# A change to a kernel

A Trainium2 kernel in raw Bass. Each change is traced through the code before it is run; then its result is given, and at the end why.

## The inputs

From the reference program:

~~~python
D_MODEL = 1024
BATCH = 1
SEQ = 256
DEPTH = 2
HEAD_DIM = 64
RMS_EPS = 1e-6
Q_BLOCK = 128
SPARSE_Q_BLOCK = 64
MLA_HEADS = 8
MLA_NOPE = 64
MLA_ROPE = 32
MLA_QK = MLA_NOPE + MLA_ROPE
MLA_V = 64
MLA_Q_RANK = 768
MLA_KV_RANK = 256
ROPE_THETA = 10000.0
MOBA_HEADS = 4
MOBA_BLOCK = 256
MOBA_TOPK = 3
DSA_HEADS = 4
IDX_HEADS = 16
IDX_DIM = 32
DSA_TOPK = 256
D_FF = -(-8 * D_MODEL // (3 * 256)) * 256
IN_WIDTHS = (MLA_Q_RANK, MLA_KV_RANK, MLA_ROPE,
             3 * MOBA_HEADS * HEAD_DIM, 3 * DSA_HEADS * HEAD_DIM,
             IDX_HEADS * IDX_DIM, IDX_DIM, IDX_HEADS, 3 * D_MODEL)
N_IN = sum(IN_WIDTHS)
kernel_name = "hybrid_mla_moba_dsa_gated_block"
_drawn_inputs = setup_inputs
def setup_inputs(seed: int = 0) -> dict:
    key = jax.random.key(seed)
    ks = iter(jax.random.split(key, 32))
    L, D = DEPTH, D_MODEL
    def w(shape, fan_in):
        return jax.random.normal(next(ks), shape, jnp.float32) * fan_in ** -0.5
    def gain(n):
        return 1.0 + 0.02 * jax.random.normal(next(ks), (L, n), jnp.float32)
    return {
        "x": jax.random.normal(next(ks), (BATCH, SEQ, D), jnp.float32),
        "c": jax.random.normal(next(ks), (BATCH, D), jnp.float32),
        "w_ada": w((L, D, 6 * D), D),
        "b_ada": 0.02 * jax.random.normal(next(ks), (L, 6 * D), jnp.float32),
        "norm1": gain(D),
        "w_in": w((L, D, N_IN), D),
        "g_cq": gain(MLA_Q_RANK),
        "w_uq": w((L, MLA_Q_RANK, MLA_HEADS * MLA_QK), MLA_Q_RANK),
        "g_ckv": gain(MLA_KV_RANK),
        "w_ukv": w((L, MLA_KV_RANK, MLA_HEADS * (MLA_NOPE + MLA_V)), MLA_KV_RANK),
        "qn_mla": gain(MLA_QK),
        "kn_mla": gain(MLA_QK),
        "qn_moba": gain(HEAD_DIM),
        "kn_moba": gain(HEAD_DIM),
        "qn_dsa": gain(HEAD_DIM),
        "kn_dsa": gain(HEAD_DIM),
        "w_br_a": w((L, MLA_HEADS * MLA_V, D), MLA_HEADS * MLA_V),
        "w_br_b": w((L, MOBA_HEADS * HEAD_DIM, D), MOBA_HEADS * HEAD_DIM),
        "w_br_c": w((L, DSA_HEADS * HEAD_DIM, D), DSA_HEADS * HEAD_DIM),
        "w_out": w((L, D, D), D),
        "norm2": gain(D),
        "w_gu": w((L, D, 2 * D_FF), D),
        "w_down": w((L, D_FF, D), D_FF),
    }
def setup_inputs(seed=0):
    import zlib
    import numpy as np
    out = dict(_drawn_inputs(seed))
    spreads = {}
    factors = {'g_cq': 8.0,
     'g_ckv': 7.176,
     'qn_mla': 8.0,
     'kn_mla': 8.0,
     'qn_moba': 8.0,
     'kn_moba': 7.447,
     'qn_dsa': 8.0,
     'kn_dsa': 8.0}
    for name, (base, spread) in spreads.items():
        noise = np.random.default_rng([zlib.crc32(name.encode()), seed]).standard_normal(out[name].shape)
        drawn = base * np.exp(spread * noise) if base else spread * noise
        out[name] = __import__('jax').numpy.asarray(drawn.astype(out[name].dtype))
    for name, factor in factors.items():
        out[name] = (out[name] * factor).astype(out[name].dtype)
    return out
~~~

## The kernel

This version passes the check below. Parts that the changes do not touch are left out, as marked.

~~~python
from contextlib import ExitStack
import numpy as np
import concourse.bass as bass
from concourse import mybir
from concourse.bass import ds
F32 = mybir.dt.float32
F32R = mybir.dt.float32r
ALU = mybir.AluOpType
ACT = mybir.ActivationFunctionType
AX_X = mybir.AxisListType.X
P = 128
D = 1024
T = 256
DEPTH = 2
KT = D // P
TT = T // P
# ... lines 17 to 19 left out
A_HEADS, A_NOPE, A_ROPE, A_QK, A_V = 8, 64, 32, 96, 64
Q_RANK, KV_RANK = 768, 256
B_HEADS = C_HEADS = 4
# ... lines 23 to 32 left out
C_G = C_IW + IDX_HEADS
C_BV = C_B + 2 * B_HEADS * HD
C_CV = C_C + 2 * C_HEADS * HD
RING = 3
SLAB = 2048
CHUNKS = 8
# ... lines 39 to 42 left out
S_UKV = S_UQ + 3
S_GATE1 = S_UKV + 1
S_BR = S_GATE1 + 10
S_OUT = S_BR + 4
S_FF = S_OUT + 4
FG = D_FF // 256
NS = S_FF + 3 * FG
# ... lines 50 to 57 left out
ROWS = 48 + 8 + 8 + 6 + 2 + 8
R_N1, R_N2, R_GQ, R_GKV, R_C = 48, 56, 64, 70, 72
K_ID = 0
# ... lines 61 to 66 left out
def constants():
    t = np.zeros((P, K_ALL), np.float32)
    t[:, K_ID:K_ID + P] = np.eye(P)
    for tok in range(TT):
        q = tok * P + np.arange(P)[:, None]
        k = np.arange(P * (tok + 1))[None, :]
        at = tok * P
        t[:, K_CM + at:K_CM + at + k.size] = np.where(k <= q, 0.0, NEG)
        t[:, K_ND + at:K_ND + at + k.size] = np.where(k <= q, -(q - k), NEG)
        half = A_ROPE // 2
# ... lines 77 to 87 left out
    def __init__(self, sem, per_layer, start=0):
        self.sem, self.per_layer, self.start = sem, per_layer, start
    def at(self, l, n):
        return l * self.per_layer + (n + self.start)
class Chain:
    def __init__(self, eng, event, l):
        self.eng, self.event, self.l, self.n = eng, event, l, 0
    def __call__(self, ins):
        ins.then_inc(self.event.sem, 1)
# ... lines 97 to 102 left out
def gate_slab_no(g):
    return S_GATE0 + g if g < 2 else S_GATE1 + g - 2
def gate_bank(g):
    return 4 + g if g < 2 else g % 3 if g < 6 else g % 2
def raw_level(s):
    two = [S_BR + 1, S_BR + 3] + [S_FF + k for k in range(NS - S_FF) if k < 4 or (k < 31 and k % 3 != 1)]
    return 16 * sum(2 if n in two else 1 for n in range(s % RING, s + 1, RING))
HEADS = [("b", h) for h in range(B_HEADS)] + [("a", h) for h in range(A_HEADS)] + [("c", h) for h in range(C_HEADS)]
# ... lines 111 to 119 stand in the diff
    with ExitStack() as ctx:
        def sb(name, shape, dt=F32):
            return ctx.enter_context(nc.sbuf_tensor(name, shape, dt))
        def event(name, per_layer, start=0):
# ... lines 124 to 127 left out
        x_t = sb("x_t", [P, KT, T])
        h_hi = sb("h_hi", [P, KT, T], F32R)
        h_lo = sb("h_lo", [P, KT, T], F32R)
        proj = sb("proj", [P, TT, C_G])
# ... lines 132 to 135 left out
        acc = sb("acc", [P, 3072])
# ... lines 137 to 143 left out
        rstd = sb("rstd", [P, T])
# ... lines 145 to 152 left out
        eps = small[:, 0:1]
# ... lines 154 to 162 left out
        ss16b = small[:, 64:80]
        qk_t = front[:, 0:16, :]
        pq_t = front[:, 16:20, :]
        own = front[:, 20:32, :].rearrange("p a b -> p (a b)")
# ... lines 167 to 173 stand in the diff
        iq_t = own[:, 2048:3072].rearrange("p (j t) -> p j t", j=4)
        ik_rep = rstd[:, :].rearrange("p (t m) -> p t m", t=TT)
        ada_raw = [front[:, 12 * i:12 * (i + 1), :].rearrange("p a b -> p (a b)") for i in range(2)]
        ada_pro = [qk_t[:, 0:8, :].rearrange("p a b -> p (a b)"), qk_t[:, 8:16, :].rearrange("p a b -> p (a b)"),
                   own[:, 0:2048]]
        vrows = proj[0:ROWS, 0, 2048:2048 + DEPTH * P].rearrange("r (l m) -> r l m", l=DEPTH)
        ident = konst[:, K_ID:K_ID + P]
        causal = konst[:, K_CM:K_CM + P + T]
        neg_dist = konst[:, K_ND:K_ND + P + T]
        k_nope = proj[:, :, 0:1024].rearrange("p t (h e) -> p t h e", h=A_HEADS)[:, :, :, 0:A_NOPE]
        silu_g = [proj[:, 0, 512 * i:512 * (i + 1)] for i in range(2)]
        glu = [proj[:, 1, 512 * i:512 * (i + 1)] for i in range(2)]
        yh, yl = y_hi[:, :, :].rearrange("p a b -> p (a b)"), y_lo[:, :, :].rearrange("p a b -> p (a b)")
        glu_hi = [yh[:, 512 * i:512 * (i + 1)] for i in range(2)]
# ... lines 188 to 193 stand in the diff
        def gate(g):
            if g < 6:
                at = [C_IQ, 1024, C_C][g // 2]
                return proj[:, g % 2, at:at + 512]
            return own[:, (g - 6) * 512:(g - 5) * 512]
        bank = [ctx.enter_context(nc.psum_tensor(f"bank{i}", [P, 512], F32)) for i in range(8)]
# ... lines 200 to 213 left out
        slab_used = event("slab_used", NS, RING)
# ... lines 215 to 222 left out
        hn_done = event("hn_done", 8)
        hhi_done = event("hhi_done", 16)
        hlo_done = event("hlo_done", 8)
# ... lines 226 to 252 left out
        gate_out = event("gate_out", 12)
# ... lines 254 to 267 left out
        p_tp = event("p_tp", NH)
        pt_out = event("pt_out", NH)
        pv_done = event("pv_done", NH)
        y_hi_done = event("y_hi_done", NH // 2)
        y_lo_done = event("y_lo_done", NH // 2)
# ... lines 273 to 281 left out
        dve_chain = event("dve_chain", DVE_LINKS)
# ... lines 283 to 396 left out
        def _(pe):
            pe.wait_ge(konst_in.sem, 16)
            pe.wait_ge(vrows_in.sem, 16 * 6 * DEPTH)
            for l in range(DEPTH):
                last = nc.tensor.transpose(bank[4][:, l * ROWS:(l + 1) * ROWS], vrows[:, l, :], ident[0:ROWS, 0:ROWS])
            last.then_inc(cols_tp.sem, 1)
            pe.wait_ge(x_in.sem, 16)
            for k in range(KT):
                for t in range(TT):
                    at = (k % 2) * T + t * P
                    last = nc.tensor.transpose(bank[k // 2][:, at:at + P], proj[:, t, k * P:(k + 1) * P], ident)
                if k % 2:
                    last.then_inc(x_tp.sem, 1)
            pe.wait_ge(ones_ok.sem, 1)
            pe.sem_inc(slab_used.sem, RING)
            def mod_columns(l, n, mods, used, between=None):
                pe.wait_ge(ada_used.sem, used)
                for j in range(6):
                    b, q = 6 + j // 4, 32 * (j % 4)
                    last = nc.tensor.matmul(bank[b][q:q + 32, :], ones[:, 0:32], acc[:, 512 * j:512 * (j + 1)],
                                            start=True, stop=True)
                last.then_inc(mod_rows.sem, 1)
# ... lines 419 to 423 left out
                for b in range(4):
                    last = nc.tensor.transpose(bank[7][:, 64 * b:64 * (b + 1)],
                                               mod_rows_sb[0:64, 512 + P * b:512 + P * (b + 1)], ident[0:64, 0:64])
                last.then_inc(mod_tp.sem, 1)
            mod_columns(0, 0, 2, KT)
            def slab(l, s0, step=0):
                pe.wait_ge(lo_ready.sem, lo_ready.at(l, step + (s0 + 1)))
# ... lines 431 to 434 left out
            def channel_slab(s0, tiles, first, final):
                slot = s0 % RING
                for o, col, offs, act_hi, act_lo, opens in tiles:
                    for n, off in enumerate(offs):
                        last = passes(o, None, None, w_hi[:, slot, off + col:off + col + P],
                                      w_lo[:, slot, off + col:off + col + P], act_hi[n], act_lo[n],
                                      first and opens and n == 0, final and n == len(offs) - 1)
                return last
            def norm_sums(l, which, b):
                for p in range(4):
                    pe.wait_ge(sq_done.sem, sq_done.at(l, 4 * which + p + 1))
                    for e in range(2):
                        last = nc.tensor.matmul(bank[b][:, 0:T], ones[:, :], norm_pair(p)[:, e * T:(e + 1) * T],
                                                start=(p == 0 and e == 0), stop=(p == 3 and e == 1))
                last.then_inc(ss_done.sem, 1)
            def chunks(l, i, which):
# ... lines 451 to 461 stand in the diff
                                o = bank[2 * cc + t][:, 0:CW]
                                nc.tensor.matmul(o, hh, wh, start=(k == 0), stop=False)
                                nc.tensor.matmul(o, hl, wh, start=False, stop=False)
                                last = nc.tensor.matmul(o, hh, wl, start=False, stop=(k == KT - 1))
                        last.then_inc(slab_used.sem, 1)
            def gate_slab(l, g, tiles=(0, 1)):
                s = gate_slab_no(g)
                slab(l, s)
                if g >= 5:
                    pe.wait_ge(gate_out.sem, gate_out.at(l, g - 2 if g < 8 else g - 1))
                hi, lo = [h_hi[:, k, :] for k in range(KT)], [h_lo[:, k, :] for k in range(KT)]
                last = channel_slab(s, [(bank[gate_bank(g)][:, m * T:(m + 1) * T], m * P, [256 * k for k in range(KT)],
                                         hi, lo, m == 0) for m in tiles], True, True)
                if 1 in tiles:
                    last.then_inc(slab_used.sem, 1)
            def token_slab(l, s, n_k, k0, width, n_chunk, cw, b0, first, final):
                slot = s % RING
                for t in range(TT):
                    for ch in range(n_chunk):
                        for kk in range(n_k):
# ... lines 482 to 487 left out
                            last = nc.tensor.matmul(o, a_hi, w_lo[:, slot, at:at + cw], start=False,
                                                    stop=(final and kk == n_k - 1))
                last.then_inc(slab_used.sem, 1)
            with pe.Fori(0, DEPTH) as l:
# ... lines 492 to 502 left out
                for t in range(TT):
                    last = nc.tensor.transpose(bank[6][:, t * P:(t + 1) * P], ik_rep[:, t, :], ident)
                last.then_inc(idx_tp.sem, 1)
                chunks(l, CHUNKS // 2 - 1, (1,))
                pe.wait_ge(chunk_out.sem, chunk_out.at(l, 2 * CHUNKS))
                for k in range(KT):
                    for t in range(TT):
                        at = (k % 2) * T + t * P
                        last = nc.tensor.transpose(bank[k // 2][:, at:at + P], proj[:, t, k * P:(k + 1) * P], ident)
# ... lines 512 to 534 left out
                for kind, base in ((0, C_C), (1, C_B)):
                    pe.wait_ge(pn_done.sem, pn_done.at(l, kind + 1))
                    for j in range(4):
                        for t in range(TT):
                            at = (j % 2) * T + t * P
                            last = nc.tensor.transpose(bank[4 + 2 * kind + j // 2][:, at:at + P],
                                                       proj[:, t, base + j * P:base + (j + 1) * P], ident)
                    last.then_inc(pair_tp.sem, 1)
# ... lines 543 to 547 left out
                for kind, src in ((0, q_a), (1, k_a)):
# ... lines 549 to 552 left out
                    for h in range(A_HEADS):
                        for t in range(TT):
                            at = (h % 2) * T + t * P
                            m = (t * A_HEADS + h) * A_QK
                            last = nc.tensor.transpose(bank[4 + h // 2][0:A_QK, at:at + P], src[:, m:m + A_QK], ident)
                    last.then_inc(mla_tp.sem, 1)
# ... lines 559 to 571 left out
                    nc.tensor.matmul(b[:, 0:P], q[:, 0:P], k[:, 0:P], start=True, stop=True)
                    nc.tensor.matmul(b[:, P:P + T], q[:, P:T], k[:, :], start=True, stop=True).then_inc(scored.sem, 1)
                def turn_p(n):
                    pe.wait_ge(p_ready.sem, p_ready.at(l, n + 1))
                    if n >= 2:
# ... lines 577 to 583 stand in the diff
                    at = {"a": P * h + A_NOPE, "b": C_BV + HD * h, "c": C_CV + HD * h}[kind]
                    pair = n // 2
                    if n % 2 == 0 and pair >= 2:
                        pe.wait_ge(y_lo_done.sem, y_lo_done.at(l, pair - 1))
                    pe.wait_ge(pt_out.sem, pt_out.at(l, n + 1))
                    r, y = HD * (n % 2), bank[2 + pair % 2]
                    nc.tensor.matmul(y[r:r + HD, 0:T], proj[:, 0, at:at + HD], pt_sb[n % 2][:, 0:T],
                                     start=True, stop=False, skip_group_check=True)
                    nc.tensor.matmul(y[r:r + HD, P:T], proj[:, 1, at:at + HD],
# ... lines 593 to 623 stand in the diff
                    pe.wait_ge(m_lo.sem, m_lo.at(l, 2 * kh + 2))
                    if o == 1:
# ... lines 626 to 645 stand in the diff
                    hi = [glu_hi[par][:, k * T:(k + 1) * T] for k in range(2)]
# ... lines 647 to 653 stand in the diff
                    for e in range(2):
                        gate_up(S_FFL + 3 * e, 6 * b, e, 2 * b + (e + 2))
                        down(S_FFL + 3 * e + 2, 6 * b, (e + 1) % 2, 2 * b + (e + 1))
                gate_up(S_FFE, 0, 0, FG - 1)
# ... lines 658 to 662 left out
            for t in range(TT):
                for k in range(KT):
                    last = nc.tensor.transpose(bank[2 * t + k // 4][:, (k % 4) * P:(k % 4 + 1) * P],
                                               x_t[:, k, t * P:(t + 1) * P], ident)
                    if k % 4 == 3:
                        last.then_inc(out_tp.sem, 1)
        @block.scalar
        def _(act):
            act.sem_inc(chunk_out.sem, 4)
            act.wait_ge(cols_tp.sem, 1)
            nc.scalar.activation(cols[:, :, :].rearrange("p l r -> p (l r)"), bank[4][:, 0:DEPTH * ROWS],
                                 ACT.Copy).then_inc(cols_ok.sem, 1)
            act.wait_ge(cols_ok.sem, 1)
            nc.scalar.activation(cond[:], cols[:, 0, R_C:R_C + KT], ACT.Silu).then_inc(cond_done.sem, 1)
            for b in range(4):
                act.wait_ge(x_tp.sem, b + 1)
                nc.scalar.activation(x_t[:, 2 * b:2 * b + 2, :].rearrange("p a t -> p (a t)"), bank[b][:, :],
                                     ACT.Copy).then_inc(x_done.sem, 2)
            def mod_rows_copy(l, n):
                act.wait_ge(mod_rows.sem, mod_rows.at(l, n))
                nc.scalar.activation(mod_rows_sb[:, 0:512], bank[6][:, :], ACT.Copy).then_inc(mod_rows_out.sem, 1)
# ... lines 684 to 686 left out
            def hi(l, s0):
                hi_loop(l, s0, 0)
            def hi_loop(l, s0, i):
                slot, n = s0 % RING, slab_words(s0)
                act.wait_ge(raw_in[slot].sem, raw_in[slot].at(l, i * (raw_level(s0 + 6) - raw_level(s0)) + raw_level(s0)))
                act.wait_ge(slab_used.sem, slab_used.at(l, 6 * i + (s0 + 1 - RING)))
                nc.scalar.activation(w_hi[:, slot, 0:n], raw[:, slot, 0:n], ACT.Copy).then_inc(hi_ready.sem, 1)
            def norm(l, which):
                for p in range(4):
                    act.wait_ge(x_done.sem, x_done.at(l, 2 * p + 2 + (8 if which else 0) - 8))
# ... lines 697 to 703 stand in the diff
                for p in range(4):
                    act.wait_ge(hn_done.sem, hn_done.at(l, 4 * which + p + 1))
                    for e in range(2):
                        k = 2 * p + e
                        nc.scalar.activation(h_hi[:, k, :], norm_pair(p)[:, e * T:(e + 1) * T], ACT.Identity,
                                             bias=shift[:, k:k + 1], scale=scale[:, k:k + 1]).then_inc(hhi_done.sem, 1)
            def chunks(l, i, which, loop):
                for cc in which:
                    for j in range(3):
                        s = 3 * cc + j + 2
                        hi_loop(l, s, i) if loop else hi(l, 6 * i + s)
                    act.wait_ge(slab_used.sem, slab_used.at(l, 6 * i + 3 * (cc + 1)))
                    for t in range(TT):
                        nc.scalar.activation(proj[:, t, ds((CHUNKS - 1 - cc) * CW - 2 * CW * i, CW)],
                                             bank[2 * cc + t][:, 0:CW], ACT.Copy).then_inc(chunk_out.sem, 1)
            def gate_act(l, g):
                s = gate_slab_no(g)
                act.wait_ge(slab_used.sem, slab_used.at(l, s + 1))
                nc.scalar.activation(gate(g), bank[gate_bank(g)][:, :], ACT.Tanh, scale=0.5).then_inc(gate_out.sem, 1)
            act.wait_ge(zeros_ok.sem, 3)
            with act.Fori(0, DEPTH) as l:
                link = Chain(act, act_chain, l)
# ... lines 726 to 732 left out
                for j in range(2):
                    nc.scalar.activation(iq_t[:, 2 * j:2 * j + 2, :].rearrange("p a t -> p (a t)"), bank[4 + j][:, :],
                                         ACT.Copy).then_inc(iqt_done.sem, 1)
                chunks(l, CHUNKS // 2 - 1, (1,), False)
                act.wait_ge(cq_tp.sem, cq_tp.at(l, 1))
                for k in range(KT):
                    nc.scalar.activation(y_hi[:, k, :], bank[k // 2][:, (k % 2) * T:(k % 2 + 1) * T], ACT.Copy,
                                         scale=pcol[:, R_GQ + k:R_GQ + k + 1]).then_inc(cq_hi.sem, 1)
# ... lines 741 to 758 left out
                for m, n in ((0, Q_RANK), (1, KV_RANK)):
                    nc.scalar.activation(ssc[:, 2 * m:2 * m + 2], ssc[:, 2 * m:2 * m + 2], ACT.Sqrt, bias=eps,
                                         scale=1.0 / n).then_inc(cq_std.sem, 1)
# ... lines 762 to 772 left out
                for t in range(TT):
                    for ch in range(2):
                        at = t * Q_RANK + 384 * ch
                        nc.scalar.activation(q_a[:, at:at + 384], bank[2 * t + ch][:, 0:384], ACT.Copy,
                                             scale=ssc[:, t:t + 1]).then_inc(uq_out.sem, 1)
                act.wait_ge(uq_out.sem, uq_out.at(l, 4))
                for h in range(IDX_HEADS):
# ... lines 780 to 782 left out
                    if h == IDX_HEADS // 2:
                        act.wait_ge(slab_used.sem, slab_used.at(l, S_UKV + 1))
                        for t in range(TT):
                            for ch in range(2):
                                nc.scalar.activation(proj[:, t, 512 * ch:512 * (ch + 1)], bank[2 * t + ch][:, :],
                                                     ACT.Copy, scale=ssc[:, 2 + t:3 + t]).then_inc(ukv_out.sem, 1)
# ... lines 789 to 793 left out
                for kind in range(2):
                    act.wait_ge(pair_tp.sem, pair_tp.at(l, kind + 1))
                    nc.scalar.activation(pq_t[:, 2 * kind:2 * kind + 2, :].rearrange("p a t -> p (a t)"),
                                         bank[4 + 2 * kind][:, :], ACT.Copy).then_inc(pq_out.sem, 1)
# ... lines 798 to 801 left out
                nc.scalar.activation(ss16, ss16, ACT.Sqrt, bias=eps, scale=1.0 / A_QK).then_inc(mstd_done.sem, 1)
# ... lines 803 to 806 left out
                nc.scalar.activation(ss16b, ss16b, ACT.Sqrt, bias=eps, scale=1.0 / A_QK).then_inc(mstd_done.sem, 1)
# ... lines 808 to 810 left out
                for kind in range(2):
                    act.wait_ge(mla_tp.sem, mla_tp.at(l, kind + 1))
                    for b in range(2):
                        m = A_HEADS * kind + 2 * b
                        nc.scalar.activation(qk_t[0:A_QK, m:m + 2, :].rearrange("p a t -> p (a t)"),
                                             bank[4 + b][0:A_QK, :], ACT.Copy).then_inc(mla_out_a.sem, 1)
                    if kind == 0:
                        gate_act(l, 6)
                        hi(l, S_GATE1 + 7)
                gate_act(l, 7)
                def expo(n):
                    kind, h = HEADS[n]
# ... lines 823 to 848 stand in the diff
                    for q in range(2):
                        act.wait_ge(m_done.sem, m_done.at(l, 2 * hf + q + 1))
                        k = 4 * hf + 2 * q
                        nc.scalar.activation(h_hi[:, k:k + 2, :].rearrange("p a t -> p (a t)"),
                                             merged(hf)[:, 512 * q:512 * (q + 1)], ACT.Copy, scale=0.5)\
                            .then_inc(m_hi.sem, 1)
                for s in range(S_OUT + 2, S_FF + 2):
                    hi(l, s)
                norm(l, 1)
                def silu_glu(s_last, step, par, i):
                    act.wait_ge(slab_used.sem, slab_used.at(l, step + (s_last + 1)))
                    nc.scalar.activation(silu_g[par], bank[4 + 2 * par][:, :], ACT.Silu).then_inc(silu_done.sem, 1)
                    act.wait_ge(glu_done.sem, glu_done.at(l, i + 1))
                    nc.scalar.activation(glu_hi[par], glu[par], ACT.Copy).then_inc(glu_hi_done.sem, 1)
# ... lines 863 to 884 left out
        def _(dve):
# ... lines 886 to 903 left out
            link = Chain(dve, dve_pro, 0)
            mod_get(0, 0, mod_a)
            def lo(l, s0, i=0):
                slot, n = s0 % RING, slab_words(s0)
                dve.wait_ge(hi_ready.sem, hi_ready.at(l, 6 * i + (s0 + 1)))
                nc.vector.tensor_tensor(w_lo[:, slot, 0:n], raw[:, slot, 0:n], w_hi[:, slot, 0:n], ALU.subtract)\
                    .then_inc(lo_ready.sem, 1)
            def coefficients(l, which, mod, c0, gain_row):
                link(nc.vector.scalar_tensor_tensor(out=mod[:, 16:24], in0=mod[:, 16:24], scalar=1.0,
                                                    in1=pcol[:, gain_row:gain_row + 8], op0=ALU.add, op1=ALU.mult))
                dve.sem_inc(coef_done.sem, 1)
            def norm(l, which):
                dve.wait_ge(std_done.sem, std_done.at(l, which + 1))
                link(nc.vector.reciprocal(rstd[:], rstd[:]))
                scale, shift = (mod_b[:, 16:24], mod_b[:, 8:16]) if which else (mod_a[:, 16:24], mod_a[:, 8:16])
                def times_rstd(p):
                    nc.vector.tensor_tensor(norm_pair(p).rearrange("p (a t) -> p a t", a=2), x_t[:, 2 * p:2 * p + 2, :],
# ... lines 921 to 938 stand in the diff
                dve.wait_ge(ada_used.sem, ada_used.at(l, before))
                nc.vector.tensor_copy(cond_now[:], cond[:, ds(2 * i, 2)]).then_inc(cond_ok.sem, 1)
                dve.wait_ge(cond_ok.sem, cond_ok.at(l, n))
            def ada_step(l, m, landed, e):
                dve.wait_ge(ada_in[e].sem, landed)
                dve.wait_ge(ada_used.sem, ada_used.at(l, m))
                nc.vector.scalar_tensor_tensor(out=acc[:], in0=ada_raw[e], scalar=cond_now[:, e:e + 1], in1=acc[:],
                                               op0=ALU.mult, op1=ALU.add).then_inc(ada_used.sem, 1)
            def chunk(l, i, cc):
# ... lines 948 to 950 left out
            with dve.Fori(0, DEPTH) as l:
                link = Chain(dve, dve_chain, l)
# ... lines 953 to 964 left out
                last = CHUNKS // 2 - 1
# ... lines 966 to 996 left out
                half = A_ROPE // 2
# ... lines 998 to 1010 left out
                def pair_norm(kind, base, ss, g0, fac):
# ... lines 1012 to 1015 left out
                    for m in range(2):
                        gm = gains[:, g0 + HD * m:g0 + HD * (m + 1)].unsqueeze(1).unsqueeze(1)\
                            .to_broadcast([P, TT, 4, HD])
                        ins = nc.vector.tensor_tensor(v[:, :, 4 * m:4 * m + 4, :], v[:, :, 4 * m:4 * m + 4, :], gm,
# ... lines 1020 to 1025 left out
                for h in range(IDX_HEADS):
# ... lines 1027 to 1029 left out
                    for t, (c0, c1) in enumerate(((0, P), (P, P + T))):
                        wt = proj[:, t, C_IW + h:C_IW + h + 1]
                        if h == 0:
                            ins = nc.vector.tensor_scalar(score[:, c0:c1], relu_b[h % 4][:, c0:c1], wt, None, ALU.mult)
                        else:
                            ins = nc.vector.scalar_tensor_tensor(out=score[:, c0:c1], in0=relu_b[h % 4][:, c0:c1],
# ... lines 1036 to 1102 left out
                for kind in range(2):
                    dve.wait_ge(mla_tp.sem, mla_tp.at(l, kind + 1))
                    for b in range(2, 4):
                        m = A_HEADS * kind + 2 * b
                        nc.vector.tensor_copy(qk_t[0:A_QK, m:m + 2, :].rearrange("p a t -> p (a t)"),
                                              bank[4 + b][0:A_QK, :]).then_inc(mla_out_d.sem, 1)
                    if kind == 0:
                        lo(l, S_GATE1 + 7)
                def scores_max(n):
                    kind, h = HEADS[n]
# ... lines 1113 to 1123 stand in the diff
                    nc.vector.tensor_scalar(negmax[n % 2], rowmax[n % 2], -slope, None, ALU.mult)\
                        .then_inc(maxed.sem, 1)
                def normalize(n):
# ... lines 1127 to 1147 stand in the diff
                    if n == 11:
# ... lines 1149 to 1155 stand in the diff
                    for q in range(2):
                        nc.vector.scalar_tensor_tensor(out=merged(hf)[:, 512 * q:512 * (q + 1)], in0=gate(2 * hf + q),
                                                       scalar=1.0, in1=bank[banks[0] + q][:, :], op0=ALU.add,
                                                       op1=ALU.mult).then_inc(m_first.sem, 1)
                    dve.wait_ge(m_first.sem, m_first.at(l, 2 * hf + 2))
                    dve.wait_ge(slab_used.sem, slab_used.at(l, S_BR + 2 * hf + 2))
                    for q in range(2):
                        g = 2 * hf + q
                        m_ = merged(hf)[:, 512 * q:512 * (q + 1)]
                        dst = [m_, gate(4 + g), gate(8 + g)]
                        for br in (1, 2):
                            ins = nc.vector.scalar_tensor_tensor(out=dst[br], in0=gate(4 * br + g), scalar=1.0,
# ... lines 1168 to 1171 left out
                        nc.vector.tensor_tensor(m_, m_, dst[2], ALU.add).then_inc(m_done.sem, 1)
                    for q in range(2):
                        k = 4 * hf + 2 * q
                        dve.wait_ge(m_hi.sem, m_hi.at(l, 2 * hf + q + 1))
                        nc.vector.scalar_tensor_tensor(out=h_lo[:, k:k + 2, :].rearrange("p a t -> p (a t)"),
                                                       in0=merged(hf)[:, 512 * q:512 * (q + 1)], scalar=0.5,
                                                       in1=h_hi[:, k:k + 2, :].rearrange("p a t -> p (a t)"),
                                                       op0=ALU.mult, op1=ALU.subtract).then_inc(m_lo.sem, 1)
                lo(l, S_OUT + 2)
                lo(l, S_OUT + 3)
                for ch in range(2):
# ... lines 1183 to 1189 stand in the diff
                def glu_step(par, i):
                    dve.wait_ge(silu_done.sem, silu_done.at(l, i + 1))
                    nc.vector.tensor_tensor(glu[par], silu_g[par], bank[5 + 2 * par][:, :], ALU.mult)\
                        .then_inc(glu_done.sem, 1)
                    dve.wait_ge(glu_hi_done.sem, glu_hi_done.at(l, i + 1))
                    nc.vector.tensor_tensor(glu_lo[par], glu[par], glu_hi[par], ALU.subtract)\
                        .then_inc(glu_lo_done.sem, 1)
                lo(l, S_FF + 2)
                glu_step(0, 0)
                lo(l, S_FF + 3)
# ... lines 1200 to 1219 left out
                dve.wait_ge(slab_used.sem, slab_used.at(l, NS))
                for k in range(KT):
                    nc.vector.scalar_tensor_tensor(out=x_t[:, k, :], in0=bank[k // 2][:, (k % 2) * T:(k % 2 + 1) * T],
                                                   scalar=mod_a[:, k:k + 1], in1=x_t[:, k, :], op0=ALU.mult,
                                                   op1=ALU.add).then_inc(x_done.sem, 1)
# ... lines 1225 to 1238 left out
~~~

## The check

Each version is built for the chip and then run in the instruction-level simulator with its race detector on. The run must end, and the outputs must be finite and agree with the reference within bounds. A version can fail by a data race, a semaphore race, a deadlock, NaN or inf, wrong values, a read of memory that it has not written, or a refusal by the build. The simulator fills memory that was never written with NaN and refuses most reads of bytes that still belong to an earlier tile.

## Change 1, to the kernel above

~~~diff
--- before.py
+++ after.py
@@ -111,9 +111,11 @@
 NH = len(HEADS)
 def head_slope(kind, h):
     return 1.0 if kind == "a" else SLOPES[2 * h + (kind == "c")]
+BR_BANKS = ((4, 6, 2), (0, 2, 4))
 PAIR_Y = [4, 5, 0, 1, 2, 3, 6, 7]
-GATE_AT = {3: 2, 7: 3, 11: 4, 15: 5}
-DVE_LINKS = 104
+GATE_STEPS = [1, 3, 5, 8, 10, 12, 15, 18]
+GATE_AT = {GATE_STEPS[2 * i + 1]: 8 + i for i in range(4)}
+DVE_LINKS = 96
 ACT_LINKS = 6
 def build(nc, x, c, w_ada, b_ada, norm1, w_in, g_cq, w_uq, g_ckv, w_ukv, qn_mla, kn_mla, qn_moba, kn_moba,
           qn_dsa, kn_dsa, w_br_a, w_br_b, w_br_c, w_out, norm2, w_gu, w_down, const, out):
@@ -167,7 +169,7 @@
         sq = acc[:, 0:1536]
         mod_rows_sb = acc[:, 0:1024]
         relu_b = [acc[:, 1536 + 384 * i:1536 + 384 * (i + 1)] for i in range(4)]
-        p_sb = [acc[:, 1536 + 384 * i:1536 + 384 * (i + 1)] for i in range(2)]
+        p_sb = [acc[:, 384 * i:384 * (i + 1)] for i in range(4)]
         pt_sb = [acc[:, 2304 + 384 * i:2304 + 384 * (i + 1)] for i in range(2)]
         q_a = own[:, 0:1536]
         k_a = own[:, 1536:3072]
@@ -188,6 +190,9 @@
         glu_lo = [yl[:, 512 * i:512 * (i + 1)] for i in range(2)]
         def norm_pair(p):
             at = 1024 + (p % 2) * 512
+            return proj[:, p // 2, at:at + 512]
+        def scaled_pair(p):
+            at = 2048 + (p % 2) * 512
             return proj[:, p // 2, at:at + 512]
         def merged(hf):
             return proj[:, hf, 0:1024]
@@ -451,11 +456,12 @@
                 for cc in which:
                     pe.wait_ge(chunk_out.sem, chunk_out.at(l, 4 * i + (2 * cc + 2 - 4)))
                     for j, (k0, n) in enumerate(KGRP):
-                        pe.wait_ge(hlo_done.sem, hlo_done.at(l, (k0 + n + 1) // 2))
                         slab(l, 3 * cc + j, 6 * i)
                         for t in range(TT):
                             for kk in range(n):
                                 k = k0 + kk
+                                if t == 0 and cc == 0 and (k % 2 == 0 or kk == 0):
+                                    pe.wait_ge(hlo_done.sem, hlo_done.at(l, k // 2 + 1))
                                 hh, hl = h_hi[:, k, t * P:(t + 1) * P], h_lo[:, k, t * P:(t + 1) * P]
                                 wh = w_hi[:, j, kk * CW:(kk + 1) * CW]
                                 wl = w_lo[:, j, kk * CW:(kk + 1) * CW]
@@ -577,7 +583,7 @@
                         pe.wait_ge(pt_out.sem, pt_out.at(l, n - 1))
                     for j in range(3):
                         last = nc.tensor.transpose(bank[6 + n % 2][:, j * P:(j + 1) * P],
-                                                   p_sb[n % 2][:, j * P:(j + 1) * P], ident)
+                                                   p_sb[n % 4][:, j * P:(j + 1) * P], ident)
                     last.then_inc(p_tp.sem, 1)
                 def weigh_v(n):
                     kind, h = HEADS[n]
@@ -593,31 +599,34 @@
                                      pt_sb[n % 2][:, T:T + P], start=False, stop=True,
                                      skip_group_check=True).then_inc(pv_done.sem, 1)
                 scores(0)
-                for n in range(NH + 2):
+                for n in range(NH + 3):
                     if n + 1 < NH:
                         scores(n + 1)
-                    if n % 2 and n < NH:
-                        gate_slab(l, 8 + n // 4, (n // 2 % 2,))
-                    if 1 <= n <= NH:
-                        turn_p(n - 1)
-                    if n >= 2:
-                        weigh_v(n - 2)
-                pe.wait_ge(y_lo_done.sem, y_lo_done.at(l, NH // 2))
-                pe.wait_ge(gate_out.sem, gate_out.at(l, 12))
+                    if 2 <= n <= NH + 1:
+                        turn_p(n - 2)
+                    if n >= 3:
+                        weigh_v(n - 3)
+                    if n in GATE_STEPS:
+                        half = GATE_STEPS.index(n)
+                        gate_slab(l, 8 + half // 2, (half % 2,))
                 for hf in range(2):
-                    banks = ((0, 2, 4), (6, 0, 2))[hf]
+                    banks = BR_BANKS[hf]
                     def branch(b0, s, base, k0, n_k, st):
                         hi, lo = [y_hi[:, k0 + k, :] for k in range(n_k)], [y_lo[:, k0 + k, :] for k in range(n_k)]
                         return channel_slab(s, [(bank[b0 + m // 2][:, (m % 2) * T:(m % 2 + 1) * T], m * P,
                                                  [base + 512 * k for k in range(n_k)], hi, lo, m % 2 == 0)
                                                 for m in range(4)], True, True)
                     s = S_BR + 2 * hf
+                    pe.wait_ge(y_lo_done.sem, y_lo_done.at(l, (B_HEADS + A_HEADS) // 2))
+                    if hf:
+                        pe.wait_ge(gate_out.sem, gate_out.at(l, 12))
                     slab(l, s)
                     branch(banks[0], s, 0, 0, 4, True).then_inc(slab_used.sem, 1)
                     slab(l, s + 1)
                     if hf:
                         pe.wait_ge(m_done.sem, m_done.at(l, 2))
                     branch(banks[1], s + 1, 0, 4, 2, True)
+                    pe.wait_ge(y_lo_done.sem, y_lo_done.at(l, NH // 2))
                     branch(banks[2], s + 1, 1024, 6, 2, True).then_inc(slab_used.sem, 1)
                 for o in range(4):
                     kh, ch = o // 2, o % 2
@@ -626,20 +635,24 @@
                         pe.wait_ge(m_first.sem, m_first.at(l, 4))
                     slab(l, S_OUT + o)
                     hi, lo = [h_hi[:, 4 * kh + k, :] for k in range(4)], [h_lo[:, 4 * kh + k, :] for k in range(4)]
-                    channel_slab(S_OUT + o, [(bank[4 + 2 * ch + m // 2][:, (m % 2) * T:(m % 2 + 1) * T], m * P,
+                    channel_slab(S_OUT + o, [(bank[(6, 0)[ch] + m // 2][:, (m % 2) * T:(m % 2 + 1) * T], m * P,
                                               [512 * k for k in range(4)], hi, lo, m % 2 == 0) for m in range(4)],
                                  kh == 0, kh == 1).then_inc(slab_used.sem, 1)
-                norm_sums(l, 1, 0)
-                def gate_up(s0, step, par, i):
+                norm_sums(l, 1, 2)
+                def gate_up(s0, step, par, i, fresh=False):
                     pe.wait_ge(glu_done.sem, glu_done.at(l, i - 1))
                     for kg in range(2):
-                        pe.wait_ge(hlo_done.sem, hlo_done.at(l, 6 + 2 * kg))
                         slab(l, s0 + kg, step)
-                        hi, lo = [h_hi[:, 4 * kg + k, :] for k in range(4)], [h_lo[:, 4 * kg + k, :] for k in range(4)]
-                        channel_slab(s0 + kg, [(bank[4 + 2 * par + e][:, m * T:(m + 1) * T], 256 * e + m * P,
-                                                [512 * k for k in range(4)], hi, lo, m == 0)
-                                               for e in range(2) for m in range(2)],
-                                     kg == 0, kg == 1).then_inc(slab_used.sem, 1)
+                        for pairs in ((0,), (1,)) if fresh else ((0, 1),):
+                            if fresh:
+                                pe.wait_ge(hlo_done.sem, hlo_done.at(l, 5 + 2 * kg + pairs[0]))
+                            ks = [2 * q + e for q in pairs for e in range(2)]
+                            hi, lo = [h_hi[:, 4 * kg + k, :] for k in ks], [h_lo[:, 4 * kg + k, :] for k in ks]
+                            last = channel_slab(s0 + kg, [(bank[4 + 2 * par + e][:, m * T:(m + 1) * T], 256 * e + m * P,
+                                                           [512 * k for k in ks], hi, lo, m == 0)
+                                                          for e in range(2) for m in range(2)],
+                                                kg == 0 and 0 in pairs, kg == 1 and 1 in pairs)
+                        last.then_inc(slab_used.sem, 1)
                 def down(s0, step, par, i, first=False, final=False):
                     pe.wait_ge(glu_lo_done.sem, glu_lo_done.at(l, i + 1))
                     slab(l, s0, step)
@@ -647,7 +660,7 @@
                     lo = [glu_lo[par][:, k * T:(k + 1) * T] for k in range(2)]
                     channel_slab(s0, [(bank[m // 2][:, (m % 2) * T:(m % 2 + 1) * T], m * P, [0, D], hi, lo, m % 2 == 0)
                                       for m in range(KT)], first, final).then_inc(slab_used.sem, 1)
-                gate_up(S_FF, 0, 0, 1)
+                gate_up(S_FF, 0, 0, 1, fresh=True)
                 gate_up(S_FF + 2, 0, 1, 1)
                 down(S_FF + 4, 0, 0, 0, first=True)
                 with pe.Fori(0, FF_PAIRS) as b:
@@ -697,7 +710,7 @@
                     nc.scalar.activation(norm_pair(p), x_t[:, 2 * p:2 * p + 2, :].rearrange("p a t -> p (a t)"),
                                          ACT.Square).then_inc(sq_done.sem, 1)
                 act.wait_ge(ss_done.sem, ss_done.at(l, which + 1))
-                nc.scalar.activation(rstd[:], bank[0 if which else 4][:, 0:T], ACT.Sqrt, bias=eps, scale=1.0 / D)\
+                nc.scalar.activation(rstd[:], bank[2 if which else 4][:, 0:T], ACT.Sqrt, bias=eps, scale=1.0 / D)\
                     .then_inc(std_done.sem, 1)
                 scale, shift = (mod_b[:, 16:24], mod_b[:, 8:16]) if which else (mod_a[:, 16:24], mod_a[:, 8:16])
                 act.wait_ge(coef_done.sem, coef_done.at(l, which + 1))
@@ -823,26 +836,26 @@
                     slope = head_slope(kind, h)
                     act.wait_ge(maxed.sem, maxed.at(l, n + 1))
                     for t, (c0, c1) in enumerate(((0, P), (P, P + T))):
-                        nc.scalar.activation(p_sb[n % 2][:, c0:c1], p_sb[n % 2][:, c0:c1], ACT.Exp,
+                        nc.scalar.activation(p_sb[n % 4][:, c0:c1], p_sb[n % 4][:, c0:c1], ACT.Exp,
                                              bias=negmax[n % 2][:, t:t + 1], scale=slope,
                                              accum_out=rowsum[n % 2][:, t:t + 1]).then_inc(exped.sem, 1)
-                for n in range(NH + 2):
+                for n in range(NH + 4):
                     if n < NH:
                         expo(n)
-                    if 1 <= n <= NH:
-                        act.wait_ge(p_tp.sem, p_tp.at(l, n))
-                        if n >= 3:
-                            act.wait_ge(pv_done.sem, pv_done.at(l, n - 2))
-                        nc.scalar.activation(pt_sb[(n - 1) % 2], bank[6 + (n - 1) % 2][:, 0:P + T], ACT.Copy)\
+                    if 2 <= n <= NH + 1:
+                        act.wait_ge(p_tp.sem, p_tp.at(l, n - 1))
+                        if n >= 4:
+                            act.wait_ge(pv_done.sem, pv_done.at(l, n - 3))
+                        nc.scalar.activation(pt_sb[n % 2], bank[6 + n % 2][:, 0:P + T], ACT.Copy)\
                             .then_inc(pt_out.sem, 1)
-                    if n >= 3 and n % 2:
-                        pair = (n - 3) // 2
+                    if n >= 5 and n % 2:
+                        pair = (n - 5) // 2
                         act.wait_ge(pv_done.sem, pv_done.at(l, 2 * pair + 2))
                         nc.scalar.activation(y_hi[:, PAIR_Y[pair], :], bank[2 + pair % 2][:, 0:T],
                                              ACT.Copy).then_inc(y_hi_done.sem, 1)
                     if n - 1 in GATE_AT:
-                        hi(l, S_GATE1 + 6 + GATE_AT[n - 1])
-                        gate_act(l, 6 + GATE_AT[n - 1])
+                        hi(l, gate_slab_no(GATE_AT[n - 1]) + 2)
+                        gate_act(l, GATE_AT[n - 1])
                 for hf in range(2):
                     for m in range(2):
                         hi(l, S_BR + 2 + 2 * hf + m)
@@ -921,18 +934,18 @@
                                             rstd[:].unsqueeze(1).to_broadcast([P, 2, T]), ALU.mult)\
                         .then_inc(hn_done.sem, 1)
                 times_rstd(0)
-                times_rstd(1)
                 for p in range(4):
-                    if p == 2:
-                        times_rstd(2)
-                        times_rstd(3)
-                    dve.wait_ge(hhi_done.sem, hhi_done.at(l, 8 * which + 2 * p + 2))
+                    dve.wait_ge(hn_done.sem, hn_done.at(l, 4 * which + p + 1))
                     for e in range(2):
                         k = 2 * p + e
-                        v = norm_pair(p)[:, e * T:(e + 1) * T]
-                        ins = nc.vector.tensor_scalar(v, v, scale[:, k:k + 1], shift[:, k:k + 1], ALU.mult, ALU.add)
-                        link(ins)
-                    nc.vector.tensor_tensor(h_lo[:, 2 * p:2 * p + 2, :].rearrange("p a t -> p (a t)"), norm_pair(p),
+                        ins = nc.vector.tensor_scalar(scaled_pair(p)[:, e * T:(e + 1) * T],
+                                                      norm_pair(p)[:, e * T:(e + 1) * T], scale[:, k:k + 1],
+                                                      shift[:, k:k + 1], ALU.mult, ALU.add)
+                    link(ins)
+                    if p + 1 < 4:
+                        times_rstd(p + 1)
+                    dve.wait_ge(hhi_done.sem, hhi_done.at(l, 8 * which + 2 * p + 2))
+                    nc.vector.tensor_tensor(h_lo[:, 2 * p:2 * p + 2, :].rearrange("p a t -> p (a t)"), scaled_pair(p),
                                             h_hi[:, 2 * p:2 * p + 2, :].rearrange("p a t -> p (a t)"), ALU.subtract)\
                         .then_inc(hlo_done.sem, 1)
             def pick_cond(l, i, n, before):
@@ -1113,11 +1126,11 @@
                     mask = {"a": causal, "b": neg_dist, "c": sel_nd[:]}[kind]
                     slope = head_slope(kind, h)
                     dve.wait_ge(scored.sem, scored.at(l, n + 1))
-                    if n >= 2:
-                        dve.wait_ge(p_tp.sem, p_tp.at(l, n - 1))
+                    if n >= 4:
+                        dve.wait_ge(p_tp.sem, p_tp.at(l, n - 3))
                     apart(dve)
                     for t, (c0, c1) in enumerate(((0, P), (P, P + T))):
-                        nc.vector.tensor_tensor_reduce(p_sb[n % 2][:, c0:c1], bank[4 + n % 2][:, c0:c1], mask[:, c0:c1],
+                        nc.vector.tensor_tensor_reduce(p_sb[n % 4][:, c0:c1], bank[4 + n % 2][:, c0:c1], mask[:, c0:c1],
                                                        1.0, NEG, ALU.add, ALU.max, rowmax[n % 2][:, t:t + 1])\
                             .then_inc(ttr_done.sem, 1)
                     dve.wait_ge(ttr_done.sem, ttr_done.at(l, 2 * n + 2))
@@ -1127,21 +1140,21 @@
                     dve.wait_ge(exped.sem, exped.at(l, 2 * n + 2))
                     link(nc.vector.reciprocal(rinv[n % 2], rowsum[n % 2]))
                     for t, (c0, c1) in enumerate(((0, P), (P, P + T))):
-                        ins = nc.vector.tensor_scalar(p_sb[n % 2][:, c0:c1], p_sb[n % 2][:, c0:c1],
+                        ins = nc.vector.tensor_scalar(p_sb[n % 4][:, c0:c1], p_sb[n % 4][:, c0:c1],
                                                       rinv[n % 2][:, t:t + 1], None, ALU.mult)
                     ins.then_inc(p_ready.sem, 1)
-                for n in range(NH + 2):
+                for n in range(NH + 4):
                     if n < NH:
                         scores_max(n)
                     if 1 <= n <= NH:
                         normalize(n - 1)
-                    if n >= 3 and n % 2:
-                        pair = (n - 3) // 2
+                    if n >= 5 and n % 2:
+                        pair = (n - 5) // 2
                         dve.wait_ge(y_hi_done.sem, y_hi_done.at(l, pair + 1))
                         nc.vector.tensor_tensor(y_lo[:, PAIR_Y[pair], :], bank[2 + pair % 2][:, 0:T],
                                                 y_hi[:, PAIR_Y[pair], :], ALU.subtract).then_inc(y_lo_done.sem, 1)
                     if n - 1 in GATE_AT:
-                        lo(l, S_GATE1 + 6 + GATE_AT[n - 1])
+                        lo(l, gate_slab_no(GATE_AT[n - 1]) + 2)
                     for step in range(2 * n, 2 * n + 2) if n < 5 else range(n + 5, n + 6):
                         if step < 16:
                             top_keys(step // 8, 1)
@@ -1149,7 +1162,7 @@
                         link(nc.vector.tensor_scalar(score[:], score[:], TAKEN / 2, NEG, ALU.is_ge, ALU.mult))
                         link(nc.vector.tensor_tensor(sel_nd[:], score[:], neg_dist, ALU.add))
                 for hf in range(2):
-                    banks = ((0, 2, 4), (6, 0, 2))[hf]
+                    banks = BR_BANKS[hf]
                     for m in range(2):
                         lo(l, S_BR + 2 + 2 * hf + m)
                     dve.wait_ge(slab_used.sem, slab_used.at(l, S_BR + 2 * hf + 1))
@@ -1183,7 +1196,7 @@
                     lo(l, S_OUT + 4 + ch)
                     dve.wait_ge(slab_used.sem, slab_used.at(l, S_OUT + 3 + ch))
                     for k in range(4 * ch, 4 * ch + 4):
-                        nc.vector.scalar_tensor_tensor(out=x_t[:, k, :], in0=bank[4 + k // 2][:, (k % 2) * T:(k % 2 + 1) * T],
+                        nc.vector.scalar_tensor_tensor(out=x_t[:, k, :], in0=bank[(6, 0)[ch] + k // 2 % 2][:, (k % 2) * T:(k % 2 + 1) * T],
                                                        scalar=mod_b[:, k:k + 1], in1=x_t[:, k, :], op0=ALU.mult,
                                                        op1=ALU.add).then_inc(x_done.sem, 1)
                 norm(l, 1)
~~~

### Trace

1. Hunks in order.
- Constants: new `BR_BANKS`; `GATE_STEPS`; `GATE_AT` becomes {3:8, 8:9, 12:10, 18:11}; `DVE_LINKS` goes 104→96.
- `p_sb` goes from two slots at acc 1536.. to four slots in acc 0:1536.
- `scaled_pair` is new, at proj columns 2048:3072.
- PE `chunks`: finer `hlo_done` waits.
- PE attention: `turn_p` and `weigh_v` each run one step later, gate halves move to `GATE_STEPS`, and the waits before the branches are split.
- Output projection: banks 6,7 and 0,1. Norm sums use bank 2. `gate_up` gains `fresh`.
- ACT: the sqrt reads bank 2, the attention loop has 20 trips, and the pt copy and y_hi come later.
- DVE: norm writes `scaled_pair`, `scores_max` waits `p_tp` at n-3, the loop has 20 trips, and the residual banks change.

2. Does `DVE_LINKS` agree with the links? The old norm linked 8 `tensor_scalar` results, and `link(ins)` now stands outside the e loop, so 4. Two norms per layer drop 8 links: 104-8=96. One link on the second instruction covers the first, because the Vector queue is strict FIFO (the Trainium skill, PSUM page). The link separates the write from the subtract that reads it.

3. Norm by hand. For p=0, `times_rstd(0)` writes norm_pair(0) and DVE waits `hn_done` 1. It writes scaled 0, links, issues `times_rstd(1)`, waits `hhi_done` 2, then subtracts. The last trip waits `hn_done` 4, with no further `times_rstd`. The norm_pair areas for p=0..3 are (0,1024), (0,1536), (1,1024), (1,1536), all distinct, and so are the scaled ones. `times_rstd` overwrites squares that PE has read, since `std_done` follows `ss_done`. ACT reads norm_pair, which nothing changes in place any more.

4. Who owns proj 2048:3072 during a norm? In layer 0, `vrows` sits at 2048:2304. PE reads it before `cols_tp`, ACT waits that before x_t, and DVE waits `std_done` after that. In norm 1 the gate and V columns may lie there. The gates are read by DVE itself, which waits `m_hi` after those reads, and the V reads end before `pv_done`, which reaches DVE through `y_hi_done`. Chunk copies into high proj columns wait `slab_used` for all three k groups, hence `hlo_done` 4, hence the last scaled read. The width is 768+256+32+768+768+512+32+16=3152, so 3072 fits.

5. `chunks`: k even waits k//2+1, giving 1,2,3,4, and `kk == 0` covers an odd group start. Only cc=0, t=0 waits. Later t and cc follow on the same PE queue, and by then the levels they need have been met.

6. `p_sb` slots: scores_max(4) reuses slot 0 and waits `p_tp.at(l, 1)`, which is turn_p(0). scores_max(15) waits 12, which is turn_p(11), slot 3. Both right. acc 0:1536 aliases `sq` and `mod_rows_sb`; some of their users, and any clearing of acc, are in omitted lines. `score[:]` and `sel_nd[:]` are indexed like separate tensors. pt_sb starts at 2304, so it is disjoint.

7. Did the looser wait free the two-slot scalars too early? negmax[n%2] is rewritten in scores_max(n), after normalize(n-2) waited `exped` at DVE step n-1. rowsum[n%2] is rewritten by expo(n), which waits `maxed` n+1. That follows the linked reciprocal of n-2. Closed.

8. Could scores(n+1) overwrite bank 4/5 before the reduce has read it? turn_p runs one step later now, so an order that came only through `p_ready` would lapse. The wait inside `scores` is in the omitted lines, so nothing printed shows a race; this remains the open point.

9. pt and y pipeline. ACT n=2 copies head 0 from bank 6 after `p_tp` 1. ACT n=4 copies head 2 into pt_sb[0] after `pv_done.at(l, 1)`, so weigh_v(0) is done. turn_p(2) waits `pt_out` 1 before bank 6. ACT n=17 handles head 15. y pair 0 is at n=5 and pair 7 at n=19, inside range(20). PE ends at n=18 with weigh_v(15). weigh_v(4), at PE step 7, waits y_lo 1, made at DVE step 5.

10. Deadlock over gates? Gate 8 halves run at PE 1 and 3, and ACT acts at n=4. Gate 9: PE 5 and 8, ACT 9. Gate 10: PE 10 and 12, ACT 13. Gate 11: PE 15 and 18, ACT 19. ACT 9 first needs `p_tp` 8, from PE 9, which needs `p_ready` 8 from DVE 8 and `pt_out` from ACT 7 and 8. No cycle. At the tail, gate 11's slab S_GATE1+9 is converted at ACT and DVE n=9, before PE 15. S_BR+1 is converted at n=19 after `slab_used` that PE 12 already gave. Gate 10 waits `gate_out` 9, and gate 8 was acted at n=4; both use bank 0. Gate 11 waits 10, for gate 9 in bank 1.

11. Branch hf=0, banks 4, 6, 2. Banks 4,5: y_lo 6 is issued at DVE n=15 after scores_max(15), so both reads are over. Banks 6,7: weigh_v(15) waited `pt_out` 16. Banks 2,3: the y_lo 8 wait. Operands: y 0..3 come from pairs 2..5, covered by count 6; y 4,5 are pairs 0,1; y 6,7 need 8 and get it.

12. The removed `gate_out` 12 wait: DVE at hf=0 reads gates 0,1,4,5,8,9. gate_slab(11) waited `gate_out` 10, and `slab_used` carries that to DVE. At hf=1 PE waits 12, which also frees banks 0,1. Banks 2 and 4 then follow `m_done` 2, which is after all hf=0 reads.

13. Output projection: o=0 writes 6,7, last read in the hf=0 merge, before `m_done` 2. o=1 writes 0,1 after `m_first` 4, exactly the hf=1 first reads. The residual reads (6,0)[ch]+k//2%2: k=0..3 gives 6,6,7,7 and k=4..7 gives 0,0,1,1. Norm sums in bank 2 follow `m_lo` 4, hence every merge read; ACT reads bank 2, agreeing. `down` writes banks 0..3 only after `hlo_done` 8, so after both the sqrt and the residual.

14. `gate_up` fresh: waits 5,6,7,8. Only kg=0, pair 0, m=0 opens, once per bank 4 and 5. m=1 finds cleared bits and overwrites, and pair 1 accumulates, matching the PSUM page's rule for one `first_mm` per bank. Offsets 512*k match rows 4kg+k. Later calls need no hlo wait, being behind level 8 on PE.

15. Operand legality: the new `tensor_scalar` works in SBUF with pointer scalars from mod tensors, all from partition 0. No GpSimd or DMA operand in PSUM appears.

16. Weighing: every printed access closes. The riskiest new access is branch hf=0 writing banks 4 and 5, closed by the y_lo wait at `(B_HEADS + A_HEADS) // 2`, since y_lo 6 follows scores_max(15). Residual doubt lies in the omitted wait of `scores` and in omitted users of acc 0:1536. The forecast is that the version passes.

Verdict before the run: it passes the check (chance of passing: 83 in 100).

### Result

The version passed the check.

## Why change 1 passed

A near version failed with a data race:

~~~text
RaceCondition: Single-core race (core 0)
READ(proj) without proper synchronization with prior op WRITE(proj) which is DVE instruction #17, but this READ is only synchronized with DVE instructions through #16.
Prior Instruction I-4671 : DVE TensorTensor wait:S[dve_chain]>=R[DVE_tmp_4668] out=[dt.float32@proj_set+1024:[[6304, 128], [1, 512]]] in=[dt.float32@x_t_set:[[2048, 128], [1, 512]], dt.float32@rstd_set:[[256, 128], [0, 2], [1, 256]]] op=AluOpType.mult  update:S[hn_done]++1
[cut]
~~~

From that version to this one (the hunks that bear on the fault; 3 others are left out):

~~~diff
--- before.py
+++ after.py
@@ -116,5 +116,5 @@
 GATE_STEPS = [1, 3, 5, 8, 10, 12, 15, 18]
 GATE_AT = {GATE_STEPS[2 * i + 1]: 8 + i for i in range(4)}
-DVE_LINKS = 104
+DVE_LINKS = 96
 ACT_LINKS = 6
 def build(nc, x, c, w_ada, b_ada, norm1, w_in, g_cq, w_uq, g_ckv, w_ukv, qn_mla, kn_mla, qn_moba, kn_moba,
@@ -930,14 +935,14 @@
                         .then_inc(hn_done.sem, 1)
                 times_rstd(0)
-                times_rstd(1)
                 for p in range(4):
-                    if p == 2:
-                        times_rstd(2)
-                        times_rstd(3)
+                    dve.wait_ge(hn_done.sem, hn_done.at(l, 4 * which + p + 1))
                     for e in range(2):
                         k = 2 * p + e
                         ins = nc.vector.tensor_scalar(scaled_pair(p)[:, e * T:(e + 1) * T],
-                                                      norm_pair(p)[:, e * T:(e + 1) * T], scale[:, k:k + 1], shift[:, k:k + 1], ALU.mult, ALU.add)
-                        link(ins)
+                                                      norm_pair(p)[:, e * T:(e + 1) * T], scale[:, k:k + 1],
+                                                      shift[:, k:k + 1], ALU.mult, ALU.add)
+                    link(ins)
+                    if p + 1 < 4:
+                        times_rstd(p + 1)
                     dve.wait_ge(hhi_done.sem, hhi_done.at(l, 8 * which + 2 * p + 2))
                     nc.vector.tensor_tensor(h_lo[:, 2 * p:2 * p + 2, :].rearrange("p a t -> p (a t)"), scaled_pair(p),
~~~

The place that could most easily have broken is the DVE norm. `times_rstd(p)` writes `norm_pair(p)`, and a `tensor_scalar` on the same engine now reads it early. In the first kernel, `hhi_done` came before that read. ACT had waited `hn_done` for the pair, so the write was complete.

The change moves the read ahead of `hhi_done`. What now orders it is `dve.wait_ge(hn_done.sem, hn_done.at(l, 4 * which + p + 1))`.

The near version lacks that line. Its message gives the prior write as a DVE TensorTensor to `proj_set+1024`, with `hn_done` as its update. That is `times_rstd` on pair 0. The READ, likely the first `tensor_scalar`, is synchronized only through DVE #16, while the write is #17.

The rule comes from the message, and the VectorE page agrees: queue order alone does not make a same-engine read-after-write safe. That page also says one intervening DVE op removes the stale read it measured. In the near version `times_rstd(1)` stands between write and read, so harm there on a chip is unproven and not run.

`link(ins)` covers the other edge, from `scaled_pair` to the subtract. It gives 4 links per norm, 8 fewer per layer, which matches 104 to 96.

The trace in hindsight. The forecast was right. Step 3 quotes the deciding wait ("DVE waits `hn_done` 1", "The last trip waits `hn_done` 4") but never says that `hhi_done` used to order this read. Step 16 then names banks 4 and 5 as the riskiest access, a different place from the one the near version broke. Step 2 leans on the left-out body of `Chain`, step 5 on the unseen `KGRP`, steps 6 and 8 on left-out lines. The pass settles, for the simulator only, the two open doubts: the wait inside `scores` and the other users of `acc` columns 0 to 1536.

To carry over. When a same-engine read is moved ahead of a cross-engine wait, check which completion that wait implied, and look for a direct wait on the producer's semaphore before the moved read.
